# A change to a kernel

A Trainium2 kernel in raw Bass. Each change is traced through the code before it is run; then its result is given, and at the end why.

## The inputs

From the reference program:

~~~python
D_MODEL = 1024
BATCH = 1
SEQ = 512
DEPTH = 1
CHUNK = 64
Q_BLOCK = 128
HEAD_DIM = 64
H_FOX = 8
H_CHK = 8
W_FOX = H_FOX * HEAD_DIM
W_CHK = H_CHK * HEAD_DIM
LEFT_CHUNKS = 8
MAX_REL = 128
N_REL = 2 * MAX_REL + 1
N_BRANCH = 2
D_FF = 4 * D_MODEL
EPS = 1e-6
NEG = -1e30
N_IN = 3 * W_FOX + H_FOX + 3 * W_CHK + N_BRANCH * D_MODEL
SPLITS = tuple(np.cumsum([W_FOX, W_FOX, W_FOX, H_FOX, W_CHK, W_CHK, W_CHK]).tolist())
DEPTH_2 = 2
N_EVEN = (DEPTH_2 + 1) // 2
N_ODD = DEPTH_2 // 2
DN_ALPHA = (2.0 * DEPTH_2) ** 0.25
DN_BETA = (8.0 * DEPTH_2) ** -0.25
LN_EPS = 1e-5
RMS_EPS = 1e-6
GLA_HEADS = 4
GLA_DK = 64
GLA_DV = 128
GLA_GATE_RANK = 16
GLA_TAU = 16.0
GLA_QK = GLA_HEADS * GLA_DK
GLA_V = GLA_HEADS * GLA_DV
GLA_SPLITS = (GLA_QK, GLA_QK, GLA_V, GLA_V, GLA_GATE_RANK)
GLA_IN = sum(GLA_SPLITS)
GLA_OFFSETS = tuple(int(o) for o in np.cumsum(GLA_SPLITS)[:-1])
RW_HEADS = 8
RW_N = 64
RW_W = RW_HEADS * RW_N
RW_DECAY_RANK = 64
RW_A_RANK = 64
RW_GATE_RANK = 160
def setup_inputs(seed=0):
    out = dict(first_inputs(seed))
    for name, value in second_inputs(seed + 1).items():
        if name != "x":
            out[name + "_2"] = value
    return out
def setup_inputs(seed=0):
    import zlib
    import numpy as np
    out = dict(_drawn_inputs(seed))
    spreads = {}
    factors = {'norm1': 7.732,
     'norm2': 3.188,
     'gla_gate_b_2': 7.721,
     'gla_norm_g_2': 8.0,
     'rwkv_w2_2': 2.979,
     'rwkv_a0_2': 8.0,
     'rwkv_k_k_2': 8.0,
     'rwkv_k_a_2': 8.0,
     'rwkv_r_k_2': 3.261,
     'rwkv_ln_g_2': 8.0,
     'rwkv_ln_b_2': 8.0,
     'mla_q_norm_g_2': 8.0,
     'mla_w_q_b_2': 3.131,
     'mla_kv_norm_g_2': 8.0}
    for name, (base, spread) in spreads.items():
        noise = np.random.default_rng([zlib.crc32(name.encode()), seed]).standard_normal(out[name].shape)
        drawn = base * np.exp(spread * noise) if base else spread * noise
        out[name] = __import__('jax').numpy.asarray(drawn.astype(out[name].dtype))
    for name, factor in factors.items():
        out[name] = (out[name] * factor).astype(out[name].dtype)
    return out
~~~

## The kernel

This version passes the check below. Parts that the changes do not touch are left out, as marked.

~~~python
import math
from contextlib import ExitStack
import numpy as np
import concourse.bass as bass
from concourse import mybir
F32 = mybir.dt.float32
F32R = mybir.dt.float32r
BF16 = mybir.dt.bfloat16
I32 = mybir.dt.int32
ACT = mybir.ActivationFunctionType
ALU = mybir.AluOpType
AX = mybir.AxisListType
P = 128
T = 512
D = 1024
KD = D // P
NT = T // P
HD = 64
# ... lines 19 to 28 left out
class Signal:
    def __init__(self, sem):
        self.sem, self.base = sem, 0
    def at(self, n):
        return self.sem, n + self.base
class Chain:
    def __init__(self, eng, signal, before=0):
        self.eng, self.counter, self.before, self.n = eng, signal, before, 0
    def link(self, instruction):
        self.n += 1
        instruction.then_inc(self.counter.sem, 1)
        self.eng.wait_ge(*self.counter.at(self.n + self.before))
class Core:
    def __init__(self, nc, ctx):
        self.nc, self.ctx, self.counters, self.stage_no, self.named = nc, ctx, {}, 0, 0
    def sb(self, ctx, name, shape, dtype=F32, side="left"):
        return ctx.enter_context(self.nc.sbuf_tensor(f"{name}_{self.stage_no}", shape, dtype, side=side))
# ... lines 46 to 60 left out
def spread(ap, count, axis=1):
    shape = list(ap.shape)
    shape.insert(axis, count)
    return ap.unsqueeze(axis).broadcast_to(shape)
# ... lines 65 to 68 left out
def constants(core, A):
    nc, ctx = core.nc, core.ctx
    core.x = core.sb(ctx, "x", [P, KD, T])
    core.ident = core.sb(ctx, "ident", [P, P])
    core.ones = core.sb(ctx, "ones", [P, 32])
    core.mean_ones = core.sb(ctx, "mean_ones", [P, P])
    core.head_ones = core.sb(ctx, "head_ones", [P, P])
# ... lines 76 to 86 stand in the diff
               ("k_a", A["rwkv_k_a_2"][0]), ("r_k", A["rwkv_r_k_2"][0].rearrange("h n -> (h n)")),
               ("rln_g", A["rwkv_ln_g_2"][0]), ("rln_b", A["rwkv_ln_b_2"][0]),
               ("mu", A["rwkv_mu_2"][0][0:14 * P]), ("mu_tail", A["rwkv_mu_2"][0][RW_IN - P:RW_IN]),
               ("q_g", A["mla_q_norm_g_2"][0]), ("kv_g", A["mla_kv_norm_g_2"][0])]
    for layer in range(2):
        for half in range(2):
# ... lines 93 to 95 left out
    for name, src in vectors:
# ... lines 97 to 101 left out
    core.places, core.row_tiles = places, -(-at // P)
    core.vec = core.sb(ctx, "vec", [P, core.row_tiles * P])
    core.v = {name: core.vec[:, at:at + n] for name, _, at, n in places}
def make_masks(core, e, chain):
# ... lines 106 to 115 left out
    chain.link(e.affine_select(out=core.causal_mask[:, T - P:T], in_=core.causal_mask[:, T - P:T],
                               compare_op=ALU.is_ge, fill=MASKED, base=0,
                               pattern=[[-1, P]], channel_multiplier=1))
# ... lines 119 to 123 left out
    chain.link(e.affine_select(out=core.in_chunk[:, :, :], in_=core.in_chunk[:, :, :],
                               compare_op=ALU.is_ge, fill=0.0, base=0,
                               pattern=[[-C32, CPT], [0, HD]], channel_multiplier=1))
    chain.link(e.affine_select(out=core.in_chunk[:, :, :], in_=core.in_chunk[:, :, :],
                               compare_op=ALU.is_ge, fill=0.0, base=C32 - 1,
                               pattern=[[C32, CPT], [0, HD]], channel_multiplier=-1))
    chain.link(e.memset(core.pick_pair_head[:, :, :], 0.0))
# ... lines 131 to 143 stand in the diff
class Span:
    def __init__(self, signal, n):
        self.sem, self.before = signal.sem, signal.base
        signal.base += n
# ... lines 148 to 169 left out
        S, (_, (_, a22)) = self.pair.seven.S, self.pair.blocks()
# ... lines 171 to 178 left out
class Weights:
# ... lines 180 to 193 left out
        load.before, self.users[room] = self.users.get(room), load
        self.loads.append(load)
        return load
    def add(self, kt, tiles, pieces, width=P):
        load = self.add_load(kt, pieces, width, self.singles % self.LOADS)
        self.singles += 1
        part = Part(self, len(self.parts), kt * tiles * width, load)
        load.freed = [self.lo.at(part.g + 1)]
        self.parts.append(part)
        return part
# ... lines 204 to 223 left out
    def load(self, e, n):
# ... lines 225 to 228 left out
        if load.chunks == 2:
# ... lines 230 to 232 left out
            for half, dst in enumerate(load.pair.seven.extra):
                e.dma_start(dst.rearrange("p (k n) -> p k n", n=P), src[:, kt // 2 * half:kt // 2 * (half + 1), :])                 .then_inc(self.landed[load.room].sem, 16)
            return
        for k0, kt, at, width, src in load.pieces:
            t, col = divmod(at, load.width)
            first = t * load.kt * load.width
            dst = self.raw_of(load)[:, first:first + load.kt * load.width].rearrange("p (k n) -> p k n", n=load.width)
            dst = dst[:, k0:k0 + kt, col:col + width]
            if src.shape[-1] < width:
                dst = dst.rearrange("p k (h n) -> p (k h) n", n=src.shape[-1])
            e.dma_start(dst, src).then_inc(self.landed[load.room].sem, 16)
# ... lines 244 to 259 left out
        last = u % self.group == self.group - 1 or u == self.tiles - 1
# ... lines 261 to 297 left out
    def __init__(self, job, u, cols, group=1):
        self.job, self.u, self.cols, self.group = job, u, cols, group
# ... lines 300 to 302 left out
class Gemm:
    BANKS, FEW = 6, 2
    def __init__(self, core, ctx, jobs, norms=(), first_parts=9, slots=5, few_banks=None, bank=None, given=0, few_first=None,
                 pair=None, ahead=None, home=None):
        self.core, self.ctx, self.weights, self.jobs, self.early = core, ctx, core.weights, jobs, first_parts
# ... lines 308 to 336 left out
        self.bank = bank or [core.ps(ctx, f"acc{r}", [P, T]) for r in range(self.BANKS)]
        few, before = False, {}
# ... lines 339 to 421 left out
        for at, src in part.sources():
# ... lines 423 to 428 left out
        for at, src in part.sources():
# ... lines 430 to 557 left out
class SevenProducts(Hook):
    def __init__(self, core, g, jobs, norm, high_at, low_at, sums_at, made_at, extra, extra_free, splits, free=None,
                 high_free=None):
        self.core, self.g, self.w, self.norm, self.splits, self.free = core, g, core.weights, norm, splits, free
# ... lines 562 to 567 left out
        self.S = core.alias(name("s"), [P, 4 * T], F32, sums_at)
# ... lines 569 to 582 left out
        core, half, w = self.core, T // 2, self.w
# ... lines 584 to 603 left out
        before = None
# ... lines 605 to 627 left out
        w, g, i, half = self.w, self.g, s.pair.i, T // 2
# ... lines 629 to 631 left out
        step = 0
# ... lines 633 to 672 left out
    def scalar_pair(self, e, s):
# ... lines 674 to 677 left out
        e.activation(self.kept[:, :], self.halves(s.banks[0])[0], ACT.Copy).then_inc(w.kept.sem, 1)
        for old in s.carried + s.pair.parts[0:1 if s.last else 2]:
            for part in g.next_of(old):
                g.split_high(e, part)
    def scalar_after(self, e, n):
        for k, after in enumerate(self.splits):
            if n == after:
# ... lines 685 to 687 left out
                e.activation(self.hi[:, k, :, :], self.t[:, k, :, :], ACT.Copy).then_inc(self.t_hi.sem, 1)
    def vector_pair(self, e, s):
# ... lines 690 to 693 left out
        for old in s.carried[:1]:
# ... lines 695 to 702 left out
        e.tensor_tensor(z[:, 0:3:2, :], p2_p6, spread(self.kept[:, :], 2), ALU.add).then_inc(w.added.sem, 1)
        for old in s.carried[1:]:
# ... lines 705 to 708 left out
        e.tensor_tensor(z[:, 3:5, :], p5_p7, spread(z[:, 2, :], 2), ALU.add).then_inc(w.added.sem, 1)
# ... lines 710 to 713 left out
        for old in (a,) if s.last else (a, b):
# ... lines 715 to 722 left out
        for k, after in enumerate(self.splits):
# ... lines 724 to 733 left out
class Keep(Epilogue):
    DVE_TAKES = (0, 0)
    def __init__(self, dst, func=None, scale=1.0):
        self.dst, self.func, self.scale = dst, func or ACT.Copy, scale
# ... lines 738 to 741 left out
    def scalar(self, e, g, s):
        e.wait_ge(*g.finished(s))
        e.activation(self.dst(s.u)[:, s.cols], s.acc, self.func, scale=self.scale).then_inc(g.act.sem, 1)
# ... lines 745 to 754 left out
    def __init__(self, dst, share, shift, first=0):
        self.dst, self.share, self.shift, self.shifted = dst, share, shift, shift.shifted
# ... lines 757 to 784 left out
    def __init__(self, core, alpha=1.0, x_ready=always):
# ... lines 786 to 877 left out
    def __init__(self, core, src, high, low, after=(-1,) * KD):
        self.src, self.high, self.low, self.after = src, high, low, after
# ... lines 880 to 882 left out
        for k, after in enumerate(self.after):
# ... lines 884 to 886 left out
        for k, after in enumerate(self.after):
# ... lines 888 to 897 left out
        self.tile, self.func, self.after = tile, func, after
        self.done = Span(core.sig("through"), len(after))
    def scalar_after(self, e, n):
        for k, after in enumerate(self.after):
# ... lines 902 to 907 left out
        self.k, self.cols, self.h, self.after, self.before = k, cols, h, after, before
class Norm(Hook):
    RING, LATE_SQUARES = T * 4, False
    def __init__(self, core, src, n, squares, high=None, low=None, in_place=True, g=None, b=None, eps=0.0, features=D,
                 spans=HALVES, level=(-1, -1), root=(0, 0), scale=(-1, -1), ready=None, readers=(), lane=0, free=None, free_bank=None):
        self.core, self.src, self.n, self.high, self.low, self.in_place = core, src, n, high, low, in_place
# ... lines 914 to 924 left out
        self.rooted, self.spread = Span(core.sig("norm_rooted"), H), Span(core.sig("norm_spread"), H)
# ... lines 926 to 948 left out
        bank, at = (self.core.stat_bank[h], T // 2) if self.H == 2 else (self.core.stat_bank[1], 0)
# ... lines 950 to 993 left out
    def level(self, e, h):
        e.wait_ge(*self.summed.at(self.last_of[h] + 1))
        sums, level, at = self.sums_of(h), self.stat_of(h, 0), h * self.quarter
        if self.early:
            e.tensor_scalar(level, self.early_sums()[:, at:at + self.quarter], self.eps * self.features, None,
                            ALU.add).then_inc(self.added.sem, 1)
            e.wait_ge(*self.added.at(h + 1))
            e.tensor_tensor(level, level, sums, ALU.add).then_inc(self.levelled.sem, 1)
        else:
            e.tensor_scalar(level, sums, 1.0 / self.features, self.eps, ALU.mult, ALU.add).then_inc(self.levelled.sem, 1)
        e.wait_ge(*self.levelled.at(h + 1))
        e.reciprocal(self.stat_of(h, 1), self.stat_of(h, 0)).then_inc(self.inverted.sem, 1)
    def scale(self, e, h, k):
        n = h * self.n + k
        x, root = self.src(k)[:, self.spans[h]], self.root_of(h)
# ... lines 1009 to 1062 left out
    def __init__(self, core, mean=(0, 0), centre=(-1, -1), **kinds):
# ... lines 1064 to 1130 left out
def norm_space(core, ctx, layer_norms=True, at=None, bank=None):
# ... lines 1132 to 1137 left out
    core.norm_squares = buffer("norm_squares", [P, Norm.RING])
    core.norm_stat = buffer("norm_stat", [P, 2, 3, P])
    if layer_norms:
        core.norm_total = buffer("norm_total", [P, T])
    else:
        core.norm_y = buffer("norm_y", [P, 4, T // 2])
    core.stat_bank = bank or [core.ps(ctx, f"norm_bank{n}", [P, T]) for n in range(2)]
# ... lines 1145 to 1163 left out
def ln_between(core, g, name, before, layer, half):
# ... lines 1165 to 1168 left out
    return LayerNorm(core, squares=squares, mean=(a + 1.5, head + 0.5), centre=(a, b), level=(a + 1, b),
                     root=(a + 4.25, head + 3.25), scale=([(b - 1, 0, 4), (b, 4, KD)], b), **kinds)
WINDOW = 2 * P
class Start(Hook):
    EARLY, LATE = (0, 1), (2, 3)
    def __init__(self, core, ctx, A, x_tok_at, scratch_at, bank):
        self.core, self.source, self.bank = core, A["x"][0].rearrange("(t p) d -> t p d", p=P), bank
        self.x_tok = core.alias("x_tok", [P, NT, D], F32, x_tok_at)
        self.rows = core.alias("rows", [P, core.row_tiles, P], F32, scratch_at)
# ... lines 1178 to 1180 left out
        self.sums, self.root, self.eps = core.sb(ctx, "start_sums", [P, NT]), core.sb(ctx, "start_root", [P, NT]), core.sb(ctx, "start_eps", [P, 1])
        self.inverse, self.inverted = core.sb(ctx, "start_inverse", [P, NT]), Span(core.sig("start_inverted"), NT)
# ... lines 1183 to 1199 left out
        core, weights = self.core, self.core.weights
# ... lines 1201 to 1206 left out
        for _, src, at, n in core.places:
            e.dma_start(self.rows[at % P:at % P + n, at // P, :], src.rearrange("(k p) -> k p", p=P))\
             .then_inc(self.loaded_rows.sem, 16)
    def gpsimd_first(self, e):
        core, g = self.core, self.gemm
        chain = Chain(e, self.masks)
        e.memset(self.eps[:, :], 1e-6).then_inc(self.eps_there.sem, 1)
        chain.link(e.memset(core.ident[:, :], 0.0))
        chain.link(e.affine_select(out=core.ident[:, :], in_=core.ident[:, :], compare_op=ALU.not_equal,
                                   fill=1.0, base=0, pattern=[[-1, P]], channel_multiplier=1))
        core.n_ident = chain.n
# ... lines 1218 to 1220 left out
        core.n_masks = chain.n
# ... lines 1222 to 1252 left out
        for half in range(2):
# ... lines 1254 to 1282 left out
    def keep(self, e, t):
        e.wait_ge(*self.turned_x.at(t + 1))
        for half in range(2):
            e.tensor_copy(self.core.x[:, 4 * half:4 * half + 4, t * P:(t + 1) * P],
                          self.raw_banks(t)[half][:, :].rearrange("p (k f) -> p k f", f=P)).then_inc(self.kept_x.sem, 1)
# ... lines 1288 to 1322 left out
class PairAttention(Hook):
    SCALE = 1
    def __init__(self, core, bank, places, queries, keys, values, out, added, ready, before=None, apart=False, turn=2,
                 split=None):
# ... lines 1327 to 1422 left out
    def scale(self, e, n):
        keys, inverse = self.unit(n)[2], self.inverse[:, n % 4:n % 4 + 1]
        e.wait_ge(*self.exped.at(n + 1))
        e.reciprocal(inverse, self.sums[:, n % 4:n % 4 + 1]).then_inc(self.inverted.sem, 1)
# ... lines 1427 to 1471 left out
class MixSplit:
# ... lines 1473 to 1476 left out
    def scalar_step(self, e, m):
        for k, step in enumerate(self.steps):
            if m == step:
# ... lines 1480 to 1482 left out
                e.activation(self.high(k), self.src(k), ACT.Copy).then_inc(self.hi.sem, 1)
# ... lines 1484 to 1488 left out
    def high_of_bank(self, e, r, bank):
        e.activation(self.high(r), bank[:, :], ACT.Copy).then_inc(self.hi.sem, 1)
# ... lines 1491 to 1545 left out
class Relative(Hook):
# ... lines 1547 to 1557 left out
    def gpsimd(self, e):
# ... lines 1559 to 1573 left out
        e.tensor_tensor(near[:, :, WINDOW - P:WINDOW], near[:, :, WINDOW - P:WINDOW],
                        spread(self.core.chunk_mask[:, :], H), ALU.add).then_inc(self.made.sem, 1)
class Rope(Hook):
# ... lines 1577 to 1589 left out
    def add(self, x, swapped, there, behind, places, scale=1.0):
        n = len(self.tiles)
        counts = [Span(self.core.sig("rope_swapped"), 32), Span(self.core.sig("rope_turned"), 3 if behind is not None else 3 * NT),
                  Span(self.core.sig("rope_placed"), 16 * len(places))]
        self.tiles.append((x, swapped, there, behind, places, scale, counts))
        return n
# ... lines 1596 to 1606 left out
    def place(self, e, n):
        x, _, _, behind, places, _, (_, turned, placed) = self.tiles[n]
        e.wait_ge(*turned.at(3 if behind is not None else 3 * NT))
        for rows, dst in places:
            e.dma_start(dst, x[rows, :]).then_inc(placed.sem, 16)
# ... lines 1612 to 1630 left out
    def gpsimd(self, e):
# ... lines 1632 to 1634 left out
        for rows, dst in places:
            e.dma_start(dst, x[rows, :]).then_inc(placed.sem, 16)
# ... lines 1637 to 1708 left out
    def mark(self, instruction, name):
        assert self.names[self.marked] == name, (self.names[self.marked], name)
        self.marked += 1
        instruction.then_inc(self.counter.sem, 1)
# ... lines 1713 to 1720 left out
    def mark(self, instruction, name):
        self.marked += 1
        assert self.index[name] == self.marked, (name, self.marked)
        instruction.then_inc(self.sem, 1)
    def of(self, name):
        return self.at(self.index[name])
GLA_HEADS, GLA_RANK, GLA_EXP = 4, 16, 40.0
class Gla(Hook):
# ... lines 1729 to 1766 left out
    def now(self, a, b, place):
# ... lines 1768 to 1805 left out
    def turn_keys(self, e, p):
        e.wait_ge(*self.dve.of(f"kx{p}"))
# ... lines 1808 to 1822 left out
    def updates(self, e, t):
        e.wait_ge(*self.values_there)
        for p in range(2):
            e.wait_ge(*self.pool.of(f"kx{p}{t}"))
# ... lines 1827 to 1887 left out
    def decay_sums(self, e, p):
# ... lines 1889 to 1893 left out
        e.wait_ge(*dve.of(f"scan{p}"))
# ... lines 1895 to 1931 left out
    def normalize(self, e, t):
        dve, heads = self.dve, lambda ap: ap.rearrange("p (h f) -> p h f", h=GLA_HEADS)
        total, var, inverse, root = (self.stat[:, t, n, :] for n in range(4))
# ... lines 1935 to 1947 left out
        e.wait_ge(*self.act.of(f"root{t}"))
        dve.mark(e.tensor_tensor(heads(self.y[:, :]), heads(self.y[:, :]), spread(root, P, 2), ALU.mult), f"normed{t}")
    def keep(self, e, t):
        e.wait_ge(*self.pe.of(f"Y{t}"))
        for half in range(2):
            self.dve.mark(e.tensor_scalar(self.o[:, 2 * half:2 * half + 2, t * P:(t + 1) * P],
                                          self.bank[half][:, 2 * P:4 * P].rearrange("p (h n) -> p h n", h=2),
                                          self.core.v["gla_g"][:, 0:1], None, ALU.mult), f"out{'ab'[half]}{t}")
# ... lines 1956 to 1990 left out
    def roots(self, e, t):
# ... lines 1992 to 1998 left out
        e.wait_ge(*self.dve.of(f"inverse{t}"))
        act.mark(e.activation(self.stat[:, t, 3, :], self.stat[:, t, 2, :], ACT.Sqrt), f"root{t}")
class LowRank(Hook):
# ... lines 2002 to 2011 left out
    def gpsimd(self, e):
        w2, a2, g2 = self.sources
        e.wait_ge(*self.free)
        for dst, src in ((self.wa[0:HD, :], w2), (self.wa[HD:P, :], a2), (self.g2[:, :], g2[0:P]),
                         (self.g2_tail[:, :], g2[P:P + 32])):
            e.dma_start(dst, src).then_inc(self.loaded.sem, 16)
RW_DECAY, RW_GN_EPS = 0.6065306597126334, 64e-5
def rwkv_chunks_stage(core, rw, decay, rate, gate, o, o_at, G, F, at):
    nc = core.nc
    J, PAIRS4 = range(2), 4
    both = lambda *names: [f"{s}{j}" for j in J for s in names]
    each = lambda s: [f"{s}{ch}" for ch in range(CPT)]
    def in_order(*pieces, first=(), second=()):
        steps = [[f"{name}.{n + ahead}" for ahead, names in pieces if 0 <= n + ahead < PAIRS4 for name in names]
# ... lines 2026 to 2044 stand in the diff
    pool_names = in_order((2, ["cx", "kh"]), (0, ["shifted", "gated", "gate", "q_decayed", "G_decayed"]),
                          first=["cx.0", "kh.0"])
    fills = [name for name in pe_names if name.split(".")[0] not in ("NORM", "ROOT", "BONUS")]
    number = {name: n for n, name in enumerate(fills)}
    BANKS = 7
    with ExitStack() as c:
        norm = core.sb(c, "rw_norm", [P, 3, P])
        Ms = [[core.sb(c, f"rw_M{j}{s}", [P, NT, HD]) for s in range(2)] for j in J]
# ... lines 2053 to 2057 left out
        cw, cx, En, Ew, t_sq = (here(f"rw_{s}", [P, T]) for s in ("cw", "cx", "En", "Ew", "sq"))
        kk, k2 = (core.sb(c, f"rw_{s}", [P, T])[:, :] for s in ("kk", "k2"))
        low = core.sb(c, "rw_low", [P, 3, T])
        wa, g2, g2_tail, loaded = core.low_rank.wa, core.low_rank.g2, core.low_rank.g2_tail, core.low_rank.loaded
        bh, kh = ([here(f"rw_{s}{n}", [P, T]) for n in range(2)] for s in ("bh", "kh"))
# ... lines 2063 to 2068 left out
        TXs = [[[core.sb(c, f"rw_TX{n}{j}{s}", [P, NT, 2, HD]) for s in range(2)] for j in J] for n in range(2)]
# ... lines 2070 to 2073 left out
        pe, pool = Named(core.sig("rw_pe"), pe_names), Named(core.sig("rw_pool"), pool_names)
        block = c.enter_context(nc.Block())
        def bank_of(name):
            return bank[number[name] % BANKS]
        def tiles4(name):
            return bank_of(name)[:, :].rearrange("p (t f) -> p t f", t=NT)
        def own(name, n=0, width=1):
            return bank_of(name)[:, n * 2 * P:(n + width) * 2 * P].rearrange("p (t w f) -> p t w f", t=NT, f=HD)
        def of_chunks(parts, p, ch):
            return parts[ch // 2][:, p, ch % 2 * NT * HD:(ch % 2 + 1) * NT * HD]
        def taker(name):
            s, p = name.split(".")
# ... lines 2086 to 2093 stand in the diff
                step(lambda ahead: n + ahead if 0 <= n + ahead < PAIRS4 else None)
        @block.gpsimd
        def _(e):
            def decays(p):
                e.wait_ge(*dve.of(f"scan.{p}"))
                pool.mark(e.tensor_tensor(cx[:, :], cw[:, :], decay[:, p, :], ALU.subtract), f"cx.{p}")
            def keys(p):
                e.wait_ge(*dve.of(f"kx.{p}"))
                e.wait_ge(*act.of(f"En.{p}"))
                if p >= 2:
                    e.wait_ge(*pe.of(f"TV.{p - 2}"))
                pool.mark(e.tensor_tensor(kh[p % 2][:, :], k2, En[:, :], ALU.mult), f"kh.{p}")
            def decayed(p):
                e.wait_ge(*dve.of(f"Q.{p}"))
# ... lines 2108 to 2116 left out
            def gates(p):
                out = o[:, o_at + p, :]
                e.wait_ge(*dve.of(f"BONUS.{p}"))
                pool.mark(e.tensor_scalar(out, out, core.v["rln_b"][:, p:p + 1], None, ALU.add), f"shifted.{p}")
                e.wait_ge(*pool.of(f"shifted.{p}"))
                e.wait_ge(*act.of(f"LG.{p}"))
# ... lines 2123 to 2134 left out
            over_steps(step)
        @block.tensor
        def _(e):
            def free(name):
                n = number[name]
                if n >= BANKS:
                    e.wait_ge(*taker(fills[n - BANKS]))
            def fill(name, emit, *needs):
                free(name)
                for need in needs:
                    e.wait_ge(*need)
                pe.mark(emit(bank_of(name)), name)
            def fill_both(s, p, tiles, out, lhsT, rhs):
# ... lines 2148 to 2155 left out
            def over_halves(lhsT, rhs, width):
                def emit(b):
                    for t in range(NT):
                        for half in range(2):
                            rows = slice(HD * half, HD * half + HD)
                            last = e.matmul(b[rows, t * width:(t + 1) * width], lhsT[rows, t, :], rhs[rows, t],
                                            start=True, stop=True)
                    return last
                return emit
# ... lines 2165 to 2182 left out
            def norm_sums(p):
                if p:
                    e.wait_ge(*dve.of(f"BONUS.{p - 1}"))
                e.wait_ge(*act.of(f"sq.{p}"))
# ... lines 2187 to 2190 left out
            def norm_roots(p):
                e.wait_ge(*act.of(f"root.{p}"))
# ... lines 2193 to 2203 left out
            def gates(p):
# ... lines 2205 to 2208 left out
                fill(f"LG.{p}", emit, act.of("sig14"))
            def chunk_products(p):
                e.wait_ge(*dve.of(f"bh.{p}"))
                for j in J:
# ... lines 2213 to 2244 stand in the diff
                if s == "BA":
                    fill_both("BA", p, range(NT), lambda b, t: b[:, t * P:(t + 1) * P], lambda rows, c: lhsT[rows, c],
                              lambda rows, c: cols[rows, 1, c])
# ... lines 2248 to 2263 left out
            def values(p):
                e.wait_ge(*act.of(f"TV.{p}"))
# ... lines 2266 to 2344 left out
            norm_sums(0)
            norm_roots(0)
            over_steps(step)
# ... lines 2348 to 2354 stand in the diff
                e.wait_ge(*act.of(f"LA.{p}"))
                if p:
                    e.wait_ge(*pool.of(f"kh.{p - 1}"))
                dve.mark(ts(k2, rate[:, p, :], -1.0, core.v["k_a"][:, p:p + 1], ALU.add, ALU.mult), f"t.{p}")
            def key_products(p):
                e.wait_ge(*dve.of(f"t.{p}"))
                dve.mark(stt(out=k2, in0=k2, scalar=1.0, in1=rw[:, 4 + p, :], op0=ALU.add, op1=ALU.mult), f"kx.{p}")
# ... lines 2362 to 2364 left out
            def last_decays(p):
                e.wait_ge(*act.of(f"Ew.{p}"))
                dve.mark(e.tensor_copy(last_w[:, p, :], Ew[:, C32 - 1:T:C32]), f"last.{p}")
            def key_norm(p):
                e.wait_ge(*pe.of(f"NORM.{p}"))
                dve.mark(ts(norm[:, 0, :], ready_bank[:, 0:P], 1e-24, None, ALU.max), f"NORM.{p}")
                e.wait_ge(*dve.of(f"NORM.{p}"))
                dve.mark(e.reciprocal(norm[:, 1, :], norm[:, 0, :]), f"inverse.{p}")
            def keys(p):
                e.wait_ge(*pe.of(f"ROOT.{p}"))
                dve.mark(tt(kk, kk, ready_bank[:, :], ALU.mult), f"kk.{p}")
                e.wait_ge(*act.of(f"Ex.{p}"))
                e.wait_ge(*dve.of(f"kk.{p}"))
# ... lines 2378 to 2381 left out
                e.wait_ge(*act.of(f"En.{p}"))
                e.wait_ge(*dve.of(f"bb.{p}"))
                dve.mark(tt(bh[p % 2][:, :], kk, En[:, :], ALU.mult), f"bh.{p}")
            def queries(p):
                dve.mark(stt(out=t_sq[:, :], in0=rw[:, p, :], scalar=core.v["r_k"][:, p:p + 1], in1=k2, op0=ALU.mult,
                             op1=ALU.mult), f"rk.{p}")
                dve.mark(tt(ar[p % 2][:, 1, :], rw[:, p, :], Ew[:, :], ALU.mult), f"rh.{p}")
            def bonus(p):
                e.wait_ge(*pe.of(f"BONUS.{p}"))
                dve.mark(tt(o[:, o_at + p, :], ready_bank[:, :], rw[:, 8 + p, :], ALU.mult), f"BONUS.{p}")
            def matrices(p):
# ... lines 2393 to 2422 stand in the diff
                    dve.mark(tt(ba[j][:, :, :], tiles4(f"BA{j}.{p}"), spread(core.tri[:, 1, :], NT), ALU.mult), f"BA{j}.{p}")
            def key_masks(p, half):
                for j in J:
                    name = f"KA{'ab'[half]}{j}.{p}"
                    e.wait_ge(*pe.of(name))
                    dve.mark(tt(ka[j][:, 2 * half:2 * half + 2, :, :].rearrange("p t a f -> p t (a f)"),
                                bank_of(name)[:, :].rearrange("p (t f) -> p t f", t=2),
                                spread(core.tri[:, 0:2, :].rearrange("p a f -> p (a f)"), 2), ALU.mult), name)
            def keep_queries(p):
                e.wait_ge(*pe.of(f"Q.{p}"))
# ... lines 2433 to 2440 left out
            def step(pair):
# ... lines 2442 to 2455 left out
                if chain is not None:
                    level(chain, 2)
# ... lines 2458 to 2460 left out
                if chain is not None:
                    level(chain, 4)
                if ahead is not None:
# ... lines 2464 to 2470 stand in the diff
                    keys(ahead)
# ... lines 2472 to 2478 stand in the diff
            keys_alone(0)
            key_norm(0)
            decays(0)
# ... lines 2482 to 2488 left out
        def _(e):
            def keep(name, dst, src):
                e.wait_ge(*pe.of(name))
# ... lines 2492 to 2499 stand in the diff
                    act.mark(e.activation(dst[:, p, :], bank_of(f"{s}.{p}")[:, :], ACT.Sigmoid, bias=core.v[bias][:, p:p + 1]),
                             f"{s}.{p}")
            def squares(p):
                if p:
                    e.wait_ge(*pe.of(f"BONUS.{p - 1}"))
                e.wait_ge(*dve.of(f"kk0.{p}"))
                act.mark(e.activation(t_sq[:, :], kk, ACT.Square), f"sq.{p}")
            def exponentials(p):
# ... lines 2508 to 2510 left out
                e.wait_ge(*dve.of(f"scan.{p}"))
# ... lines 2512 to 2515 left out
            def root(p):
                e.wait_ge(*dve.of(f"inverse.{p}"))
                act.mark(e.activation(norm[:, 2, :], norm[:, 1, :], ACT.Sqrt), f"root.{p}")
            def begin(p):
                e.wait_ge(*pe.of(f"TA.{p}"))
# ... lines 2521 to 2536 left out
            def step(pair):
# ... lines 2538 to 2546 left out
                if chain is not None:
                    powers(chain, 4, 0)
                if tail is not None:
                    values(tail)
                if ahead is not None:
                    exponentials(ahead)
                if chain is not None:
                    powers(chain, 8, 1)
# ... lines 2555 to 2562 stand in the diff
                    finish(tail)
                else:
                    act.mark(e.activation(low[:, 1, :], rw[:, 13, :], ACT.Sigmoid), "sig13")
                    act.mark(e.activation(low[0:32, 2, :], rw[96:P, 14, :], ACT.Sigmoid), "sig14")
# ... lines 2567 to 2575 left out
class States(Hook):
    ROOM = 3
    CENTRE, VAR, ROOT = (0.75, 1.75, 2.75, 3.75), (1.25, 2.25, 3.25, 4.25), (3.5, 4.0, 4.75, 5.5)
    def __init__(self, core, o, y, q, G, S, gate, squares, stat, early, bank):
# ... lines 2580 to 2586 left out
        level = lambda t: [f"var{t}", f"inverse{t}"]
# ... lines 2588 to 2639 left out
    def tensor(self, e, a, b):
# ... lines 2641 to 2648 left out
        for t in range(NT):
            if a <= self.VAR[t] < b:
                e.wait_ge(*self.act.of(f"sq{t}"))
# ... lines 2652 to 2657 left out
        for t in range(NT):
            if a <= self.ROOT[t] < b:
                e.wait_ge(*self.act.of(f"root{t}"))
# ... lines 2661 to 2675 left out
    def level(self, e, t):
        e.wait_ge(*self.pe.of(f"var{t}"))
        self.dve.mark(e.tensor_scalar(self.stat_of(0, t), self.stat_bank[:, 0:P], 1.0 / HD, RW_GN_EPS, ALU.mult, ALU.add),
                      f"var{t}")
        e.wait_ge(*self.dve.of(f"var{t}"))
        self.dve.mark(e.reciprocal(self.stat_of(1, t), self.stat_of(0, t)), f"inverse{t}")
    def finish(self, e, t):
        y, out = self.tile(self.y, t), self.o[:, 4:8, t * P:(t + 1) * P]
        e.wait_ge(*self.pe.of(f"root{t}"))
# ... lines 2685 to 2760 left out
    def root(self, e, t):
        e.wait_ge(*self.dve.of(f"inverse{t}"))
# ... lines 2763 to 2822 left out
    def add(name, tiles, kt, pieces, group=1):
        jobs[name] = Job(w, name, tiles, kt, pieces, group)
# ... lines 2825 to 2946 left out
def mix_and_ffn(core, ctx, A, o, o_at, wide, wide_at):
# ... lines 2948 to 2969 left out
    J["branch"].bind(lambda s, k: (hid_hi[:, 4 * (s.u % 2) + k, :], hid_lo[:, 4 * (s.u % 2) + k, :]), branch_ready,
                     GatedSum(wide, y, tile_of(core.AH), tile_of(core.AL), sigmoids.wait))
# ... lines 2972 to 3038 left out
def even_out_to_end(core, ctx, A, o, o_at, out):
# ... lines 3040 to 3051 left out
    wide = core.wide
# ... lines 3053 to 3097 left out
    kv_norm = Norm(core, tile_of(o, 6), 2, [Square(k, WHOLE, 0, head + 4 + k, head + 7) for k in range(2)],
                   tile_of(kv_hi), tile_of(kv_lo), g=core.v["kv_g"], eps=1e-6, features=MLA_KV, spans=(WHOLE,),
                   level=(head + 6,), root=(head + 9,), scale=(head + 8,), readers=(v0,),
                   ready=lambda k, h: J["kv"].epilogue.there(g, g.sub_of(J["kv"], k, 1)))
    there = [g.last_sub(J["q"], k).n for k in range(6)]
    q_norm = Norm(core, tile_of(o), 6, [Square(k, WHOLE, 0, there[k], there[k] + 1.5) for k in range(6)],
                  tile_of(core.AH), tile_of(core.AL), g=core.v["q_g"], eps=1e-6, features=MLA_Q, spans=(WHOLE,),
                  level=(v0 - 1,), root=(v0 + 3,), scale=(v0 + 2,), readers=(g.start_of(J["qr0"]),), lane=1,
# ... lines 3106 to 3157 left out
def places_over(span, n, behind):
    total, found = sum(t for _, t in span) - behind, []
    for i in range(n):
        left = behind + (i + 0.5) / n * total
# ... lines 3162 to 3178 left out
class TokenEnd(Hook):
# ... lines 3180 to 3233 left out
    def finish(self, e, t):
        mean, var = self.moments[:, t, 0:1], self.moments[:, t, 1:2]
        level, inverse, root = (s[:, t:t + 1] for s in (self.level, self.inverse, self.root))
# ... lines 3237 to 3259 left out
def first_block(core, A, scratch, o, o_at):
    with ExitStack() as c:
        activations(core, c)
        wide, wide_at = core.sb(core.free_wide, "wide", [P, 2 * KD, T], side="right"), core.nc.sbuf_top
# ... lines 3264 to 3309 left out
~~~

## The check

Each version is built for the chip and then run in the instruction-level simulator with its race detector on. The run must end, and the outputs must be finite and agree with the reference within bounds. A version can fail by a data race, a semaphore race, a deadlock, NaN or inf, wrong values, a read of memory that it has not written, or a refusal by the build. The simulator fills memory that was never written with NaN and refuses most reads of bytes that still belong to an earlier tile.

## Change 1, to the kernel above

~~~diff
--- before.py
+++ after.py
@@ -76,11 +76,11 @@
     core.centre = core.sb(ctx, "centre", [P, P])
     core.head_ident = core.sb(ctx, "head_ident", [P, HD])
     core.chunk_mask = core.sb(ctx, "chunk_mask", [P, P], BF16)
-    core.tri = core.sb(ctx, "tri", [P, 3, P])
+    core.tri = core.sb(ctx, "tri", [P, 2, P])
     core.in_chunk = core.sb(ctx, "in_chunk", [P, CPT, HD])
     core.scan_keep = core.sb(ctx, "scan_keep", [P, T])
     core.pick_pair_head = core.sb(ctx, "pick_pair_head", [P, 4, P])
-    core.of_own_half = core.sb(ctx, "of_own_half", [P, 2, HD])
+    core.of_own_half = core.sb(ctx, "of_own_half", [P, HD])
     vectors = [("norm2", A["norm2"][0]), ("final", A["final_norm"]),
                ("gla_b", A["gla_gate_b_2"][0]), ("gla_g", A["gla_norm_g_2"][0]),
                ("w0", A["rwkv_w0_2"][0]), ("a0", A["rwkv_a0_2"][0]), ("k_k", A["rwkv_k_k_2"][0]),
@@ -131,13 +131,12 @@
     pick = core.pick_pair_head[:, :, :].rearrange("p n (j f) -> p n j f", j=2)
     chain.link(e.affine_select(out=pick, in_=pick, compare_op=ALU.not_equal, fill=1.0, base=0,
                                pattern=[[-32, 4], [-16, 2], [0, HD]], channel_multiplier=1))
-    for n, (base, step) in enumerate([(-1, 1), (0, 1), (-1, -1)]):
+    for n, (base, step) in enumerate([(-1, 1), (0, 1)]):
         tri = core.tri[:, n, :].rearrange("p (c f) -> p c f", f=C32)
         chain.link(e.tensor_copy(tri, core.in_chunk[:, :, 0:C32]))
         chain.link(e.affine_select(out=core.tri[:, n, :], in_=core.tri[:, n, :], compare_op=ALU.is_ge,
                                    fill=0.0, base=base, pattern=[[step, P]], channel_multiplier=-step))
-    for n, src in enumerate((core.tri[:, 0, :], core.tri[:, 2, :])):
-        chain.link(e.tensor_tensor(core.of_own_half[:, n, :], src[:, 0:HD], src[:, HD:P], ALU.add))
+    chain.link(e.tensor_tensor(core.of_own_half[:, :], core.tri[:, 0, 0:HD], core.tri[:, 0, HD:P], ALU.add))
 def activations(core, ctx):
     core.AH = core.sb(ctx, "act_hi", [P, KD, T], F32R)
     core.AL = core.sb(ctx, "act_lo", [P, KD, T], F32R)
@@ -2026,19 +2025,19 @@
                  for n in range(-1, PAIRS4)]
         return list(first) + steps[0] + list(second) + sum(steps[1:], [])
     low_of = lambda *pairs: [f"{s}.{p}" for p in pairs for s in ("LW", "LA")]
-    pe_names = in_order((1, ["MT0", "MT1", "BONUS"]), (0, ["TA", "TB"] + both("BA") + both("KAa")), (1, both("M2", "T2")),
-                        (0, both("KAb") + ["TK", "TV"]), (1, both("M4", "TX4")), (2, ["NORM"]), (0, both("AV")),
-                        (1, both("M8", "TX8")), (0, ["LG"] + both("P")), (1, both("M16", "X8")), (0, ["Q"]), (2, ["ROOT"]),
+    pe_names = in_order((1, ["MT0", "MT1", "BONUS"]), (0, ["TA", "TB"] + both("BA") + both("KAa")), (1, both("T2")),
+                        (0, both("KAb") + ["TK", "TV"]), (1, both("TX4")), (2, ["NORM"]), (0, both("AV")),
+                        (1, both("TX8")), (0, ["LG"] + both("P")), (1, both("TX16")), (0, ["Q"]), (2, ["ROOT"]),
                         (0, each("G")), (1, both("X16")), (0, each("F")), (0, ["Y"]),
                         first=low_of(0, 1) + ["NORM.0", "ROOT.0"], second=low_of(2, 3))
-    dve_names = in_order((1, both("M", "T") + both("X1") + ["BONUS"]), (0, both("BA") + both("KAa")), (1, both("T2")), (0, both("KAb")),
-                         (2, ["kk0", "t"]), (1, both("T4", "X2")), (2, ["kx", "scan"]), (1, both("T8", "X4")),
-                         (2, ["last", "NORM", "inverse"]), (1, both("X8")), (0, ["Q"]), (2, ["kk", "ah", "bb", "bh"]),
+    dve_names = in_order((1, both("T") + both("M") + both("X1") + ["BONUS"]), (0, both("BA") + both("KAa")), (1, both("M2")), (0, both("KAb")),
+                         (2, ["kk0", "t"]), (1, both("X2", "M4")), (2, ["kx", "scan"]), (1, both("X4", "M8")),
+                         (2, ["last", "NORM", "inverse"]), (1, both("X8", "M16")), (0, ["Q"]), (2, ["kk", "ah", "bb", "bh"]),
                          (0, each("G")), (1, both("X16")), (2, ["rk", "rh"]),
                          first=["low_a"] + [f"{s}.0" for s in ("kk0", "NORM", "inverse", "scan", "t", "kx", "last", "kk", "ah",
                                                                "bb", "bh", "rk", "rh")])
-    act_names = in_order((0, ["TA", "TB"]), (1, both("M2")), (0, ["TK", "TV"]), (2, ["sq"]), (1, both("M4")), (0, both("AV")),
-                         (2, ["Ew", "En", "Ex"]), (1, both("M8")), (0, ["LG"] + both("P")), (1, both("M16")), (2, ["root"]),
+    act_names = in_order((0, ["TA", "TB"]), (1, both("T2")), (0, ["TK", "TV"]), (2, ["sq"]), (1, both("T4")), (0, both("AV")),
+                         (2, ["Ew", "En", "Ex"]), (1, both("T8")), (0, ["LG"] + both("P")), (2, ["root"]),
                          (0, each("F") + ["Y"]),
                          first=["tanh", "sq.0"] + low_of(0, 1) + [f"{s}.0" for s in ("root", "Ew", "En", "Ex")],
                          second=["sig13", "sig14"] + low_of(2, 3))
@@ -2086,8 +2085,8 @@
             if s[:2] == "MT":
                 return dve.of(f"T{s[2:]}.{p}")
             if s[:2] == "TX":
-                return dve.of(f"X{int(s[2]) // 2}{s[3:]}.{p}")
-            by_act = s[0] in "LMFPY" or s[:2] in ("TA", "TB", "TK", "TV", "AV")
+                return dve.of(f"M16{s[-1]}.{p}" if s[2:-1] == "16" else f"X{int(s[2:-1]) // 2}{s[-1]}.{p}")
+            by_act = s[0] in "LFPY" or s[:2] in ("TA", "TB", "TK", "TV", "AV", "T2")
             return (act if by_act else dve).of(name)
         def over_steps(step):
             for n in range(-1, PAIRS4):
@@ -2213,32 +2212,25 @@
                     free(f"MT{j}.{p}")
                 a, b = ar[p % 2][:, 0, :], bh[p % 2]
                 for t in range(NT):
-                    for n, (left, right) in enumerate(((a, b), (b, a))):
-                        for half in range(2):
-                            cols = slice(t * P + HD * half, t * P + HD * half + HD)
-                            for j in J:
-                                rows, out = slice(HD * j, HD * j + HD), bank_of(f"MT{j}.{p}")[HD * half:HD * half + HD, :]
-                                last = e.matmul(out[:, n * 2 * P + t * HD:n * 2 * P + (t + 1) * HD], left[rows, cols],
-                                                right[rows, cols], start=True, stop=True)
-                                if t == NT - 1 and n == 1 and half == 1:
-                                    pe.mark(last, f"MT{j}.{p}")
+                    for half in range(2):
+                        cols = slice(t * P + HD * half, t * P + HD * half + HD)
+                        for j in J:
+                            rows, out = slice(HD * j, HD * j + HD), bank_of(f"MT{j}.{p}")[HD * half:HD * half + HD, :]
+                            last = e.matmul(out[:, t * HD:(t + 1) * HD], b[rows, cols], a[rows, cols], start=True, stop=True)
+                            if t == NT - 1 and half == 1:
+                                pe.mark(last, f"MT{j}.{p}")
             def level(p, power):
                 for j in J:
                     now, TX = Ms[j][power.bit_length() % 2 ^ 1], TXs[p % 2][j]
                     if power == 1:
-                        fill(f"M2{j}.{p}", over_halves(TX[0][:, :, 0, :], now, HD), dve.of(f"T{j}.{p}"))
-                        fill(f"T2{j}.{p}", over_halves(now, TX[0][:, :, 0, :], HD))
+                        fill(f"T2{j}.{p}", over_halves(now, TX[0][:, :, 0, :], HD), dve.of(f"M{j}.{p}"))
                         continue
                     both = TX[power.bit_length() % 2 ^ 1]
-                    fill(f"M{2 * power}{j}.{p}", over_halves(both[:, :, 0, :], now, HD), dve.of(f"T{power}{j}.{p}"),
-                         act.of(f"M{power}{j}.{p}"))
-                    if power < 8:
-                        fill(f"TX{2 * power}{j}.{p}", over_halves(now, both, 2 * HD), dve.of(f"X{power // 2}{j}.{p}"))
-                    else:
-                        fill(f"X8{j}.{p}", over_halves(now, both[:, :, 1, :], HD), dve.of(f"X4{j}.{p}"))
+                    fill(f"TX{2 * power}{j}.{p}", over_halves(now, both, 2 * HD), act.of(f"T{power}{j}.{p}"),
+                         dve.of(f"M{power}{j}.{p}"), dve.of(f"X{power // 2}{j}.{p}"))
             def last_level(p):
                 for j in J:
-                    fill(f"X16{j}.{p}", over_halves(Ms[j][0], TXs[p % 2][j][0][:, :, 1, :], HD), act.of(f"M16{j}.{p}"),
+                    fill(f"X16{j}.{p}", over_halves(Ms[j][0], TXs[p % 2][j][0][:, :, 1, :], HD), dve.of(f"M16{j}.{p}"),
                          dve.of(f"X8{j}.{p}"))
             def score_both(s, p, lhsT):
                 cols = ar[p % 2]
@@ -2348,7 +2340,7 @@
         @block.vector
         def _(e):
             tt, ts, stt = e.tensor_tensor, e.tensor_scalar, e.scalar_tensor_tensor
-            mask_T, mask_M, ident = core.of_own_half[:, 0, :], core.of_own_half[:, 1, :], core.head_ident[:, :]
+            mask_T, ident = core.of_own_half[:, :], core.head_ident[:, :]
             def keys_alone(p):
                 dve.mark(ts(kk, rw[:, 4 + p, :], core.v["k_k"][:, p:p + 1], None, ALU.mult), f"kk0.{p}")
             def key_rates(p):
@@ -2393,30 +2385,36 @@
                 for j in J:
                     TX = TXs[p % 2][j]
                     e.wait_ge(*pe.of(f"MT{j}.{p}"))
-                    dve.mark(tt(Ms[j][0][:, :, :], own(f"MT{j}.{p}")[:, :, 0, :], spread(mask_M, NT), ALU.mult), f"M{j}.{p}")
-                    dve.mark(tt(TX[0][:, :, 0, :], own(f"MT{j}.{p}", 1)[:, :, 0, :], spread(mask_T, NT), ALU.mult), f"T{j}.{p}")
+                    dve.mark(tt(TX[0][:, :, 0, :], own(f"MT{j}.{p}")[:, :, 0, :], spread(mask_T, NT), ALU.mult), f"T{j}.{p}")
+                for j in J:
+                    e.wait_ge(*dve.of(f"T{j}.{p}"))
+                    dve.mark(e.transpose(Ms[j][0][:, :, :], TXs[p % 2][j][0][:, :, 0, :]), f"M{j}.{p}")
                 for j in J:
                     TX = TXs[p % 2][j]
-                    e.wait_ge(*dve.of(f"T{j}.{p}"))
                     dve.mark(tt(TX[1][:, :, 1, :], TX[0][:, :, 0, :], spread(ident, NT), ALU.add), f"X1{j}.{p}")
             def squares(p):
                 for j in J:
-                    e.wait_ge(*pe.of(f"T2{j}.{p}"))
-                    dve.mark(e.tensor_copy(TXs[p % 2][j][1][:, :, 0, :], own(f"T2{j}.{p}")[:, :, 0, :]), f"T2{j}.{p}")
+                    e.wait_ge(*act.of(f"T2{j}.{p}"))
+                    dve.mark(e.transpose(Ms[j][1][:, :, :], TXs[p % 2][j][1][:, :, 0, :]), f"M2{j}.{p}")
             def level(p, power):
                 for j in J:
-                    name, old, new = f"TX{2 * power}{j}.{p}", TXs[p % 2][j][power // 2 % 2], TXs[p % 2][j][power // 2 % 2 ^ 1]
-                    e.wait_ge(*pe.of(name))
-                    dve.mark(e.tensor_copy(new[:, :, 0, :], own(name, 0, 2)[:, :, 0, :]), f"T{2 * power}{j}.{p}")
+                    name, old, new = f"TX{2 * power}{j}.{p}", TXs[p % 2][j][power.bit_length() % 2 ^ 1], TXs[p % 2][j][power.bit_length() % 2]
+                    if power < 8:
+                        e.wait_ge(*act.of(f"T{2 * power}{j}.{p}"))
+                        T = new[:, :, 0, :]
+                    else:
+                        e.wait_ge(*pe.of(name))
+                        T = own(name, 0, 2)[:, :, 0, :]
                     add(p, j, power, old, new, own(name, 0, 2)[:, :, 1, :])
+                    dve.mark(e.transpose(Ms[j][power.bit_length() % 2][:, :, :], T), f"M{2 * power}{j}.{p}")
             def add(p, j, power, old, new, part):
                 e.wait_ge(*dve.of(f"X{power // 2}{j}.{p}"))
                 dve.mark(tt(new[:, :, 1, :], old[:, :, 1, :], part, ALU.add), f"X{power}{j}.{p}")
-            def last_levels(p, power):
+            def last_level(p):
                 for j in J:
-                    name, TX = f"X{power}{j}.{p}", TXs[p % 2][j]
+                    name, TX = f"X16{j}.{p}", TXs[p % 2][j]
                     e.wait_ge(*pe.of(name))
-                    add(p, j, power, TX[power // 8 % 2], TX[power // 8 % 2 ^ 1], own(name)[:, :, 0, :])
+                    add(p, j, 16, TX[0], TX[1], own(name)[:, :, 0, :])
             def score_masks(p):
                 for j in J:
                     e.wait_ge(*pe.of(f"BA{j}.{p}"))
@@ -2464,7 +2462,7 @@
                     last_decays(ahead)
                     key_norm(ahead)
                 if chain is not None:
-                    last_levels(chain, 8)
+                    level(chain, 8)
                 if tail is not None:
                     keep_queries(tail)
                 if ahead is not None:
@@ -2472,7 +2470,7 @@
                 if tail is not None:
                     keep_transitions(tail)
                 if chain is not None:
-                    last_levels(chain, 16)
+                    last_level(chain)
                 if ahead is not None:
                     queries(ahead)
             dve.mark(e.tensor_copy(low[HD:P, 0, :], rw[HD:P, 12, :]), "low_a")
@@ -2492,8 +2490,9 @@
                 act.mark(e.activation(dst, src, ACT.Copy), name)
             def powers(p, power, dst):
                 for j in J:
-                    name = f"M{power}{j}.{p}"
-                    keep(name, Ms[j][dst][:, :, :], own(name)[:, :, 0, :])
+                    fill, wide = (f"T2{j}.{p}", 1) if power == 2 else (f"TX{power}{j}.{p}", 2)
+                    e.wait_ge(*pe.of(fill))
+                    act.mark(e.activation(TXs[p % 2][j][dst][:, :, 0, :], own(fill, 0, wide)[:, :, 0, :], ACT.Copy), f"T{power}{j}.{p}")
             def rates(p):
                 for s, dst, bias in (("LW", decay, "w0"), ("LA", rate, "a0")):
                     e.wait_ge(*pe.of(f"{s}.{p}"))
@@ -2555,8 +2554,6 @@
                 if tail is not None:
                     keep(f"LG.{tail}", gate[:, tail, :], bank_of(f"LG.{tail}")[:, :])
                     solutions(tail)
-                if chain is not None:
-                    powers(chain, 16, 0)
                 if ahead is not None:
                     root(ahead)
                 if tail is not None:
~~~

### Trace

1. Hunks in order.
- `core.tri` shrinks to [P,2,P] and `of_own_half` to [P,HD].
- The mask loop makes two triangles, and one folded sum follows it.
- `pe_names`, `dve_names` and `act_names` are rewritten: M fills go; T2, TX4, TX8, TX16 remain; DVE marks M, ACT marks T2, T4, T8.
- `taker` maps TX16 to M16 and T2 to ACT.
- `chunk_products` makes only b×a, in columns 0:256 of the MT bank.
- PE `level` drops the M products; `last_level` waits on DVE.
- DVE makes each M with `e.transpose`, in `matrices`, `squares` and `level`.
- ACT `powers` copies T into `TXs`; `powers(chain, 16, 0)` goes.

2. Does a DVE transpose give a full transpose of a 64×64 matrix? The Trainium skill's VectorE page says it transposes only 32×32 blocks, each separately. `tri` is copied from `in_chunk[:, :, 0:C32]` viewed as (c f), so it is block diagonal with 32-blocks. `of_own_half` adds `tri[:,0,0:HD]` and `tri[:,0,HD:P]`: rows 0–31 keep columns 0–31, rows 32–63 keep 32–63, rows 64–95 keep 0–31, rows 96–127 keep 32–63. T is masked with it, so every off-diagonal 32-block is zero, and powers of T stay block diagonal. Transposing each block where it stands is then the exact transpose. For partition 70, column 5, the value moves to partition 69, column 6, within the same block. The values close.

3. Are the transpose operands legal? `Ms` is [P,NT,HD] with `core.sb`'s default F32; source T is [P,4,64], row step 128, inner run 64 = two blocks. 128 and 64 are multiples of 32. Sources are SBUF except M16, whose T is `own(name, 0, 2)[:, :, 0, :]` in a PSUM bank. VectorE reads PSUM, and this is its only tensor input. The skill lists the DVE path as SBUF to SBUF but states no ban on a PSUM source; whether the builder adds one is not shown. This remains the least supported operand.

4. Do the matmul operands match? MT now uses lhsT=b, rhs=a, formerly n=1 at columns 256+t·64; now it is at t·64, and `own(f"MT{j}.{p}")` reads 0:256 with w=1. The mark condition `t == NT - 1 and half == 1` fires once per j, MT0 then MT1, matching the list.

5. Buffers over the powers. PE reads `Ms[bit_length % 2 ^ 1]`: power 1→0, 2→1, 4→0, 8→1. DVE writes M→0, M2→1, M4→0 (power 2, bit length 2), M8→1, M16→0; `last_level` reads `Ms[j][0]`. T lies in TX[0], T2 in the other slot, T4 in 0, T8 in 1. The `powers(chain, 2, …)` call is left out; PE and DVE both expect TX[1], and the removed code had M2 in `Ms[1]`. X1→TX[1], X2→TX[0], X4→TX[1], X8→TX[0], X16→TX[1]. The product lhsT=M8, rhs=(T8,X4) gives T16 and T8·X4; then M16 with X8 gives T16·X8. X16 lands where it landed before (`TX[16 // 8 % 2 ^ 1]` = TX[1]).

6. Name orders. DVE `matrices` emits T0,T1,M0,M1,X10,X11 as `both("T") + both("M") + both("X1")`. `level` emits X then M per j, as `both("X2","M4")` gives X20,M40,X21,M41; power 8 gives X80,M160,X81,M161 and sits after `key_norm`, before Q, as listed. PE emits T20,T21, then TX pairs. ACT: T4 before `values`, T8 after `exponentials`, then LG, P and root. The marks agree where calls are printed; the remaining call sites are left out.

7. Is any read unordered? T2 on PE waits M{j}, whose index follows T on DVE. TX4 waits T2 on ACT, M2 and X1 on DVE. ACT's T4 overwrites TX[0].T, read by DVE M and X1 and by PE T2: ACT waits TX4, which waited for X1. T8 overwrites TX[1].T, read by M2 and TX4: TX8 waited for M4 and X2. M4 overwrites `Ms[0]`, read by PE T2: DVE waited on ACT T4, after TX4, and PE completes matmuls in order. M8 over M2 follows TX8; M16 over M4 follows TX16. M of pair 1 over M16 of pair 0 waits MT of pair 1, after X16 on PE. These close.

8. Same-engine RAW on DVE: M waits `dve.of(T)`. X1 lost its own wait, but the M loop already waited for T0 and T1. `add` waits the preceding X; X16 waits PE, which needed X8.

9. PSUM collisions: can ACT and DVE read one TX bank together? For powers 2 and 4, DVE first waits `act.of(f"T{2 * power}…")`, so X's read follows ACT's. For power 8 only DVE reads. Refill: TX4 and TX8 are freed by X2 and X4, both after ACT's copy; TX16 by M16, the last reader; MT by T; T2 by ACT. The bank is free in each case.

10. Deadlock by seven banks? Trip n=-1: LW.0,LA.0,LW.1,LA.1 are fills 0–3, MT 4–5, T2 6–7, TX4 8–9, TX8 10–11, TX16 12–13, X16 14–15. Fill 11 needs T0; 14 needs ACT T21; 15 needs X20; each precedes. Middle trip, counted from MT0 as 0: TX40 at 14 needs KAa1, P0 at 21 needs X20, Q at 25 needs X40, X160 at 30 needs M160, F1 needs G0. Last trip has no chain fills, so its waits name only tail fills.

New waits: X20 waits ACT T40, behind sq, which needs kk0, earlier on DVE. X40 waits T80, behind `exponentials`, whose printed wait is scan, earlier on DVE; its other lines are left out. No cycle appears.

11. `tri[:,2,:]` has no printed reader left; `tri[:, 0:2, :]` still fits. Both index-0 and index-1 uses of `of_own_half` became one tile.

12. Weighing: no printed line yields a fault. The riskiest new access is DVE's transpose as the sole source of M, closed by the 32-block mask; M16's PSUM source leaves a small refusal risk. The forecast is a pass.

Verdict before the run: it passes the check (chance of passing: 81 in 100).

### Result

The version passed the check. It also gave the right result on a Trainium2 chip.

## Why change 1 passed

A near version failed with a data race:

~~~text
PsumBankConflict: PSUM bank conflict (core 0): Activation READ(rw_bank6_3) and the earlier DVE READ(rw_bank6_3) both use PSUM bank 6, partitions 0-31, and nothing orders them: the earlier instruction is DVE instruction #819 and engine Activation is only synchronized with DVE instructions through #814.
Prior Instruction I-10756 : DVE StreamTranspose wait:S[rw_pe]>=10 out=[dt.float32@rw_M01_3_set:[[256, 128], [1, 256]]] in=[dt.float32@rw_bank6_3_set:[[512, 128], [1, 256]]]  update:S[rw_dve]++1
[cut]
~~~

From that version to this one (the hunks that bear on the fault; 3 others are left out):

~~~diff
--- before.py
+++ after.py
@@ -2399,12 +2395,17 @@
             def squares(p):
                 for j in J:
-                    e.wait_ge(*pe.of(f"T2{j}.{p}"))
-                    dve.mark(e.transpose(Ms[j][1][:, :, :], own(f"T2{j}.{p}")[:, :, 0, :]), f"M2{j}.{p}")
+                    e.wait_ge(*act.of(f"T2{j}.{p}"))
+                    dve.mark(e.transpose(Ms[j][1][:, :, :], TXs[p % 2][j][1][:, :, 0, :]), f"M2{j}.{p}")
             def level(p, power):
                 for j in J:
-                    name, old, new = f"TX{2 * power}{j}.{p}", TXs[p % 2][j][power // 2 % 2], TXs[p % 2][j][power // 2 % 2 ^ 1]
-                    e.wait_ge(*pe.of(name))
-                    dve.mark(e.transpose(Ms[j][power.bit_length() % 2][:, :, :], own(name, 0, 2)[:, :, 0, :]), f"M{2 * power}{j}.{p}")
+                    name, old, new = f"TX{2 * power}{j}.{p}", TXs[p % 2][j][power.bit_length() % 2 ^ 1], TXs[p % 2][j][power.bit_length() % 2]
+                    if power < 8:
+                        e.wait_ge(*act.of(f"T{2 * power}{j}.{p}"))
+                        T = new[:, :, 0, :]
+                    else:
+                        e.wait_ge(*pe.of(name))
+                        T = own(name, 0, 2)[:, :, 0, :]
                     add(p, j, power, old, new, own(name, 0, 2)[:, :, 1, :])
+                    dve.mark(e.transpose(Ms[j][power.bit_length() % 2][:, :, :], T), f"M{2 * power}{j}.{p}")
             def add(p, j, power, old, new, part):
                 e.wait_ge(*dve.of(f"X{power // 2}{j}.{p}"))
~~~

The easiest place to break was a PSUM bank that ACT and DVE would both read. ACT copies T out of it in `powers`. DVE takes its transpose in `squares` from SBUF instead: `e.wait_ge(*act.of(f"T2{j}.{p}"))`, then `TXs[p % 2][j][1][:, :, 0, :]`. In `level`, powers 2 and 4 also wait for ACT's copy before `add` reads the bank. At power 8 DVE alone reads it.

The near version transposed `own(f"T2{j}.{p}")[:, :, 0, :]` after `pe.of`. Its message fits that line. `wait:S[rw_pe]>=10` is T20.0: LW.0, LA.0, LW.1, LA.1, NORM.0, ROOT.0, MT0.0, MT1.0 and BONUS.0 come first. T20.0 is fill 6, hence bank 6, and the output is `rw_M01_3`. The Activation read is likely the T20.0 copy, as its instruction is cut. The transpose waited only for PE, and by the message Activation was synchronized with DVE only through #814.

The deciding rule is in the message and the Trainium skill's PSUM page: two engines may not access one bank and quadrant at once, and that page counts two reads. By that page the near version could give errors or wrong data on a chip (not run).

The values hold because the mask keeps T inside 32×32 blocks, so DVE's block transpose is the full one.

The trace in hindsight. The forecast was right. Step 9 decided it, with step 2 for the values. Step 10 has one false sentence: in the last trip TA.3 and TB.3 reuse the banks of X160.3 and X161.3, chain fills of the trip before, so the waits there do not name only tail fills. DVE takes both in that earlier trip, so no cycle follows. Two wordings are also off: step 1 says TX16 remains, though the diff adds it, and step 11 says the index-1 use of `of_own_half` became one tile, though `mask_M` was dropped. Recounted: TX40 at 14 follows KAa1 at 7, X160 at 30 follows TX160 at 23, F1 at 33 follows G0 at 26; the `Ms` and `TXs` slots of step 5 also stand. Step 12 ranked the transpose's values as the riskiest access, while the near version failed at the shared bank that step 9 had already closed. The result settles step 3's doubt about a PSUM source for M16. It also settles what steps 5, 6, 10 and 11 rested on left-out lines for: the `powers(chain, 2, …)` call, other call sites, the rest of `exponentials`, and any reader of `tri[:,2,:]`.

To carry over. When a change lets a second engine derive something from a matmul result that another engine already copies out of PSUM, check that their reads of the bank are ordered, reads against reads included. When a DVE transpose replaces a matmul product, check that the mask keeps the data inside 32×32 blocks.
